# A change to a kernel

A Trainium2 kernel in raw Bass. Each change is traced through the code before it is run; then its result is given, and at the end why.

## The inputs

From the reference program:

~~~python
D_MODEL = 1024
BATCH = 1
SEQ = 256
DEPTH = 2
GRID_W = 64
CTX_LEN = 256
HEAD_DIM = 64
A_HEADS = 8
A_KV_HEADS = 2
B_HEADS = 8
NB_KH_MAX = 8
NB_KW = 16
C_HEADS = 16
C_KV_HEADS = 2
C_WINDOW = 128
Q_BLOCK = 128
D_FF = 2816
CONV_W = 3
ROPE_THETA = 10000.0
LN_EPS = 1e-5
RMS_EPS = 1e-6
NEG = -1e30
DN_ALPHA = (2 * DEPTH) ** 0.25
DN_BETA = (8 * DEPTH) ** -0.25
N_EVEN = (DEPTH + 1) // 2
N_ODD = DEPTH // 2
A_Q = A_HEADS * HEAD_DIM
A_KV = A_KV_HEADS * HEAD_DIM
B_W = B_HEADS * HEAD_DIM
EVEN_IN = A_Q + 2 * A_KV + 3 * B_W
EVEN_MIX = A_Q + B_W
C_Q = C_HEADS * HEAD_DIM
C_KV = C_KV_HEADS * HEAD_DIM
ODD_IN = C_Q + 2 * C_KV
ODD_MIX = C_Q
EPS = 1e-6
CONV_CH = 512
CONV_WIDTH = 31
N_HEADS = 8
V_DIM = 2 * HEAD_DIM
QK_W = N_HEADS * 2 * HEAD_DIM
ATTN_W = N_HEADS * V_DIM
ROPE_BASE = 10000.0
POOL_CH = 512
POOL_WINDOWS = (2, 4, 8, 16)
POOL_GROUP = POOL_CH // len(POOL_WINDOWS)
N_BRANCH = 3
D_FF_2 = -(-(8 * D_MODEL) // (3 * 256)) * 256
N_MOD = 6
COL_A = 0
def setup_inputs(seed=0):
    out = dict(first_inputs(seed))
    for name, value in second_inputs(seed + 1).items():
        if name != "x":
            out[name + "_2"] = value
    return out
def setup_inputs(seed=0):
    import zlib
    import numpy as np
    out = dict(_drawn_inputs(seed))
    spreads = {}
    factors = {'ctx': 4.601,
     'ada_b': 5.574,
     'ev_q_gain': 8.0,
     'ev_k_gain': 8.0,
     'ev_rpb': 8.0,
     'od_sink': 8.0,
     'ffn_conv_b': 8.0,
     'g_pre_mix_2': 6.291,
     'g_post_mix_2': 6.661,
     'b_gate_2': 8.0,
     'conv_b_2': 8.0,
     'conv_ln_g_2': 8.0,
     'conv_ln_b_2': 8.0,
     'lam_q1_2': 8.0,
     'lam_k1_2': 8.0,
     'lam_q2_2': 3.695,
     'lam_k2_2': 4.314,
     'subln_g_2': 8.0,
     'g_pre_ffn_2': 5.025,
     'g_post_ffn_2': 7.005}
    for name, (base, spread) in spreads.items():
        noise = np.random.default_rng([zlib.crc32(name.encode()), seed]).standard_normal(out[name].shape)
        drawn = base * np.exp(spread * noise) if base else spread * noise
        out[name] = __import__('jax').numpy.asarray(drawn.astype(out[name].dtype))
    for name, factor in factors.items():
        out[name] = (out[name] * factor).astype(out[name].dtype)
    return out
~~~

## The kernel

This version passes the check below. Parts that the changes do not touch are left out, as marked.

~~~python
from contextlib import ExitStack
import math
import numpy as np
import concourse.bass as bass
from concourse import mybir
F32 = mybir.dt.float32
F32R = mybir.dt.float32r
ALU = mybir.AluOpType
ACT = mybir.ActivationFunctionType
AX_X = mybir.AxisListType.X
P = 128
D = 1024
KC = D // P
S = 256
TOK = 2 * S
TT = TOK // P
HD = 64
FF = 2816
FC = FF // P
GRID_W = 64
# ... lines 21 to 36 left out
    at, out = 0, {}
# ... lines 38 to 41 left out
V1, NV1 = columns([("mod_b", 48), ("ln_g", 16), ("ln_b", 16), ("conv_w", 3 * 2 * FC), ("conv_b", 2 * FC),
# ... lines 43 to 53 left out
class Linear:
    def __init__(self, name, groups, tiles, n, emptied, kind="features", halved=True, source=None, first=0, skip=0):
        self.name, self.groups, self.tiles, self.n, self.kind, self.halved = name, groups, tiles, n, kind, halved
# ... lines 57 to 62 stand in the diff
    def halved_at(self, g):
        return self.halved
def plan_linears():
# ... lines 66 to 68 left out
    for l in range(2):
# ... lines 70 to 82 left out
        plan += [Linear(f"up1_{l}", 2 * FC, [8], n, "vector")]
# ... lines 84 to 87 left out
        else:
            plan += [Linear("down1_1", 8, DOWN, n, "scalar")]
    plan += [Linear(f"{k}_0_ctx", 8, [8], S, "scalar", source=f"{k}_0", first=S) for k in ("q", "v")]
    for l in range(2):
# ... lines 92 to 105 left out
        plan += [Linear(f"up2_{l}", 2 * FC, [8], n, ("scalar", "vector"))]
# ... lines 107 to 110 left out
        else:
            plan += [Linear("down2_1", 8, DOWN, n, "scalar")]
    slab, emptied, last, half = 0, {"scalar": 0, "vector": 0}, {0: None, 1: None}, 0
    for i, L in enumerate(plan):
        L.next = plan[i + 1] if i + 1 < len(plan) else None
        L.slab0, L.half0 = slab, half
        L.empty0 = dict(emptied)
        L.before = dict(last)
# ... lines 119 to 126 left out
SPARE = 11
def plan_spare():
    order, loads = {}, {}
    uses, last = [0] * SPARE, [0] * SPARE
    for parts, places in ((("1_1_0",), [("mix1_0", g, 3) for g in (4, 5, 6)] + [("mix1_0", 7, 2), ("up1_0", 3, 5)]),
                          (("2_1_0", "2_1_1"), [("merge_0", g, 1) for g in (5, 6, 7)] +
                           [("out_0", g, 2) for g in (4, 5, 6, 7)] + [("up2_0", 3, 21)]),
                          (("2_1_2",), [("merge_1", g, 1) for g in (5, 6, 7)] +
                           [("out_1", g, 2) for g in (4, 5, 6, 7)] + [("up2_1", 3, 5)])):
        slabs = iter([(part, k) for part in parts for k in range(16)])
        slot = 8
        for name, g, count in places:
            for _ in range(count):
                one = next(slabs)
                uses[slot] += 1
                order[one] = (len(order) + 1, slot, uses[slot], last[slot])
                last[slot] = len(order)
# ... lines 144 to 146 left out
def build(nc, T):
# ... lines 148 to 150 left out
    with ctx:
        def sem(name):
            return ctx.enter_context(nc.semaphore(name))
        bank = [ctx.enter_context(nc.psum_tensor(f"bank{i}", [P, 512], F32)) for i in range(8)]
# ... lines 155 to 159 left out
        def view(name, at, words, dt=F32):
            return nc.alloc_sbuf_tensor_at(name, [P, words], dt, offset=at)
        def sb(name, words):
            return view(name, region(words), words)
        R_H, R_L = region(KC * TOK), region(KC * TOK)
        R_1, R_2, R_C = region(24 * TOK), region(24 * TOK), region(8 * TOK)
        R_W, R_WH = region(RING * SLAB * P), region(RING * SLAB * P)
        X_ = sb("x", KC * TOK)
        BIG = view("big", R_1, 24 * TOK)
        QK_ = view("qk", R_2, 16 * TOK)
        VT_ = view("v_tokens", R_2 + 4 * 16 * TOK, TT * D)
        HF = view("h_space", R_H, KC * TOK)
        LF = view("l_space", R_L, KC * TOK)
        SC_ = view("conv_space", R_C, 8 * TOK)
        TMP_ = sb("tmp", 2 * TOK)
        RS_ = sb("rstd", TOK)
        raw = view("ring", R_W, RING * SLAB * P)
# ... lines 177 to 186 left out
        smax = sb("smax", NS)
        ssum = sb("ssum", NS)
        srec = sb("srec", NS)
        ssink = sb("ssink", NS)
        assert where[0] <= nc.sbuf_usable_end
        HH_, HL_ = view("h_high", R_H, KC * TOK, F32R), view("h_low", R_L, KC * TOK, F32R)
        FH_, FL_ = view("f_high", R_1, FC * TOK, F32R), view("f_low", R_2, FC * TOK, F32R)
# ... lines 194 to 204 stand in the diff
        spare = view("spare_slabs", R_1, SPARE * SLAB * P)
        VALUES1, VALUES2 = [SC[:, i, :] for i in range(2)], [G[:, 22 + i, :] for i in range(2)]
# ... lines 207 to 213 left out
        PW = S + 2 * POOL_PAD
        PADS = BIG[:, 0:12 * PW]
        PP = PADS[:, 0:8 * PW].rearrange("p (c s n) -> p c s n", c=4, s=2)
# ... lines 217 to 231 left out
        def vcol(layer, at, n=1):
            return vec[:, bass.ds(at + NV * (layer % 2), n)]
        first_landed = [sem(f"first_slab_landed{i}") for i in range(16)]
        first_rows, x_in = sem("first_mod_rows_done"), {0: sem("x_in0"), 2: sem("x_in2"), 4: sem("x_in4")}
        landed = [sem(f"slab_landed{i}") for i in range(RING)]
# ... lines 237 to 242 stand in the diff
        bias_in, lam_in = sem("bias_in"), sem("lam_in")
        silu_c, padded_clear, rows_clear, pick_ready = sem("silu_c_ready"), sem("padded_clear"), sem("mod_rows_clear"), sem("pick_ready")
# ... lines 245 to 264 left out
        hid_ready = sem("hidden_ready")
# ... lines 266 to 292 left out
        class At:
# ... lines 294 to 297 left out
            def full(self):
                return self.g * self.L.per + (self.L.per + self.L.slab0)
# ... lines 300 to 330 left out
        def turns(eng, L, body, ahead=None, between=None):
# ... lines 332 to 349 left out
        def begin(L, ahead, slabs=range(AHEAD_SLABS)):
# ... lines 351 to 354 left out
        def units_pair(qchunk, kchunk, chunk0, vcols, tiles, mask, sink, shared):
            out = []
            for c in range(8 if sink else 4):
                for qt in tiles:
# ... lines 359 to 362 left out
                    out.append(dict(
                        subs=[(G[rows, qchunk + c, qt * P:(qt + 1) * P], G[rows, kchunk + (0 if shared else c), keys])
                              for rows in halves],
                        T=keys.stop - keys.start, diff=False, sink=c if sink else None,
# ... lines 367 to 383 left out
        ATT = {
            "global": units_pair(0, 4, 0, 0, range(4), None, False, True),
            "near": units_pair(5, 9, 4, P, range(4), lambda h, qt: BIAS[:, h, qt, :], False, False),
            "window": units_pair(1, 0, 0, 0, range(2), lambda h, qt: MASKC[:, qt, :], True, True),
            "diff_0": units_diff(range(4)),
# ... lines 389 to 394 stand in the diff
            MODS[name] = (0, SC[:, 7, :], 0)
        for name in ("1_0_1", "1_0_2", "2_0_0"):
            MODS[name] = (0, SC[:, 6, :], 0)
# ... lines 398 to 411 left out
        for share, last in zip(TAP_SHARE, CONV_DONE):
            assert 3 * share["glu"] + 4 * share["p"] + 8 * share["q"] + 16 * share["kv"] + (last + 1) * share["gate"] >= 4 * (CONV_TAPS - 1)
        block = ctx.enter_context(nc.Block())
        @block.sync
        def _(sp):
# ... lines 417 to 421 left out
            for L in ORDER:
                w = T["w_" + L.source]
                def load(at):
                    for j in range(L.per):
                        n = at.g * L.per + (L.slab0 + j)
                        if not (isinstance(n, int) and n < RING):
                            sp.wait_ge(slab_done, n - (RING - 1))
# ... lines 429 to 438 left out
                        for one in SPARE_LOADS.get((L.name, at.g), ()) if isinstance(at.g, int) else ():
# ... lines 440 to 444 left out
                        if L.name == "ev_qk" and isinstance(n, int) and n == 1:
# ... lines 446 to 452 left out
        def _(pe):
            n = Tally()
            def linear(name, rhs, waits=(), extra=None, arriving=None, between=None):
# ... lines 456 to 458 left out
                def free(at):
                    if isinstance(at.g, int) and at.g < 2:
# ... lines 461 to 465 left out
                def slab(at, j):
                    if L.halved_at(at.u):
# ... lines 468 to 470 left out
                def tile(at, j, i, kc):
                    out = bank[at.u % 2][:, 0:L.n]
# ... lines 473 to 479 stand in the diff
                        ins = pe.matmul(out, wl[:, cols], high, start=False, stop=last)
                    else:
                        ins = pe.matmul(out, raw[:, cols], rhs(kc, at), start=first, stop=last)
                    if i == tiles - 1:
                        ins.then_inc(slab_done, 1)
                def arrived(kc):
                    pe.wait_ge(arriving[0], arriving[1] + kc + 1)
                def group(at):
                    opening = arriving is not None and isinstance(at.g, int) and at.g < 2
                    if opening and L.per == 1 and L.groups > 1:
# ... lines 490 to 495 left out
                        for kc in range(KC):
                            arrived(kc)
                            for one in pair:
                                tile(one, 0, kc, kc)
# ... lines 500 to 503 left out
                    kc = 0
                    for j in range(L.per):
                        slab(at, j)
                        for i in range(L.tiles_of(at.u, j)):
                            if opening and at.g == 0:
                                arrived(kc)
                            tile(at, j, i, kc)
                            kc += 1
# ... lines 512 to 523 left out
            def mod_slab(name, k):
# ... lines 525 to 528 left out
                mod_products(name, k, raw[:, at.slot(j):at.slot(j) + SLAB * P]).then_inc(slab_done, 1)
# ... lines 530 to 571 left out
            def value_turn(src, last, tiles):
                n["value"] += 1
                j = n["value"]
                pe.wait_ge(emptied["scalar"], last)
# ... lines 576 to 590 left out
            def attend(name):
# ... lines 592 to 612 left out
                def values(u):
# ... lines 614 to 617 left out
                    last = unit["T"] // P - 1
                    for t in range(last + 1):
                        for i, rows in enumerate(unit["rows"]):
                            p = probt[(sets * u + i) % len(probt)][:, t * P:(t + 1) * P]
                            if diff:
                                ins = pe.matmul(OUTB[:, 0:P], p, unit["v"][i][t], start=(t == 0), stop=(t == last))
                            else:
                                ins = pe.matmul(OUTB[rows, 0:P], unit["v"][i][t], p, start=(t == 0), stop=(t == last))
# ... lines 626 to 650 left out
            def coming():
                n["h"] += KC
                return h_ready, n["h"] - KC
            def of_h(w, first=0):
# ... lines 655 to 660 stand in the diff
            def seam_down(i):
                if i == 0:
# ... lines 663 to 684 left out
            for l in range(2):
                w = TOK if l == 0 else S
                if l == 0:
                    linear("ev_qk", of_h(TOK), arriving=coming())
# ... lines 689 to 703 left out
                else:
                    eq, ek = LIN["od_q"].empty0["scalar"], LIN["od_k"].empty0["scalar"]
                    def turn_chunks(chunks):
                        for j in chunks:
                            rope(G[:, j, 0:S], (emptied["scalar"], eq + j if j else ek + 1))
                    linear("od_q", of_h(S), chunk_ready(), between=seam_od)
                    linear("od_k", of_h(TOK), arriving=coming(), extra=lambda g: turn_chunks((1, 2)))
# ... lines 711 to 716 left out
                linear(f"mix1_{l}", lambda kc, at: (OH[:, kc, 0:w], OH[:, 8 + kc, 0:w]), arriving=coming())
# ... lines 718 to 723 left out
                else:
                    linear("k_0_ctx", of_h(S, S), chunk_ready(), between=seam_up)
# ... lines 726 to 732 stand in the diff
                    linear("down1_0_lat", of_f(S))
                    linear("down1_0_ctx", of_f(S, S), between=seam_down)
# ... lines 735 to 741 left out
            linear("q_0_ctx", of_h(S, S), extra=last_norm)
# ... lines 743 to 755 left out
            for l in range(2):
                w = TOK if l == 0 else S
                linear(f"glu_{l}", of_h(w), arriving=coming())
                linear(f"p_{l}", of_h(w))
                linear(f"q_{l}", of_h(S))
                eq, ek = (LIN[f"{k}_{l}"].empty0["scalar"] for k in ("q", "k"))
                linear(f"k_{l}", of_h(LIN[f"k_{l}"].n), extra=lambda g: rope(QK[:, g, 0:S], (emptied["scalar"], eq + g + 1)))
                values_by_token(f"v_{l}", VALUES2,
                                lambda g: rope(QK[:, 8 + g, 0:S], (emptied["scalar"], ek + g + 1)))
                for i in range(3):
                    linear(f"gate_{l}_{i}", of_h(w), extra=lambda g: conv_norm(8 * i + g, l, w))
                n["pool"] += 4
                linear(f"group_{l}", lambda kc, at: PM[:, at.g, 0:w], [(pool_ready, n["pool"])])
# ... lines 769 to 789 left out
                def branch_halves(kc, at):
                    c = 4 * (at.g % 2) + kc
                    return HH[:, c, 0:w], CL[:, c, 0:w]
                linear(f"branch_{l}", branch_halves, [(h_ready, halves - 4)], extra=head)
                for part in beside:
                    mod_turn(part)
                linear(f"merge_{l}", lambda kc, at: (OH[:, kc, 0:w], OH[:, 8 + kc, 0:w]), arriving=coming())
                for part in beside:
                    stored()
                linear(f"out_{l}", of_h(w), arriving=coming())
# ... lines 800 to 807 left out
                spare_slabs(part, range(2))
                square_stat(f"out_{l}", QK[:, 8:16, :], 3)
                spare_slabs(part, range(2, (15, 12)[l]))
# ... lines 811 to 823 stand in the diff
                    stored()
                    linear("down2_0_ctx", of_f(S, S))
                    linear("down2_0_lat", of_f(S), between=lambda i: bridge(i, S))
                    linear("k_1_ctx", of_h(S, S), arriving=coming(), between=lambda i: bridge(i, 0))
                    values_by_token("v_1_ctx", VALUES2, lambda g: bridge(8 + g, 0))
            square_stat("down2_1", O, 3)
        @block.scalar
        def _(act):
            n = Tally()
            def ahead(what):
                if what is None or not what[0].L.halved_at(what[0].u):
# ... lines 835 to 838 left out
                nc.scalar.copy(wh[:, cols], raw[:, cols]).then_inc(high_ready, 1)
            def products(name, body, between=None):
                turns(act, LIN[name], body, ahead, between)
            def copies(name, dst, scale=lambda g: False, after=None, between=None):
                L = LIN[name]
                def one(at):
                    act.wait_ge(slab_done, at.full())
# ... lines 846 to 850 left out
                    else:
                        ins = nc.scalar.copy(dst(at), src)
# ... lines 853 to 855 left out
                products(name, one, between)
            def values_by_token(name, spaces, beside=None, between=None):
                L = LIN[name]
                tiles, first = L.n // P, L.first // P
                def turned(c):
# ... lines 861 to 863 left out
                    nc.scalar.copy(VT[:, first:first + tiles, c * P:(c + 1) * P], src).then_inc(value_copied, 1)
                def one(at):
                    act.wait_ge(slab_done, at.full())
                    nc.scalar.copy(spaces[at.g % 2][:, 0:L.n], bank[at.u % 2][:, 0:L.n]).then_inc(emptied["scalar"], 1)
                    if beside is not None:
                        beside(at.g)
                    if at.g:
# ... lines 871 to 876 stand in the diff
                    act.wait_ge(first_rows, 1)
                elif (name, 15) in SPARE_ORDER:
                    act.wait_ge(spare_done, SPARE_ORDER[name, 15][0])
                else:
                    act.wait_ge(slab_done, At(LIN["mod" + name], 3, 1, None).full())
                nc.scalar.copy(space[:, 0:256], bank[b][:, 0:256]).then_inc(rows_copied, 1)
# ... lines 883 to 889 stand in the diff
                        ins = nc.scalar.activation(TMP[:, at.u % 2, s * S:s * S + S], bank[at.u % 2][:, i * S:i * S + S],
                                                   ACT.Copy, scale=MOD[:, k, bass.ds(at.g + (L.skip + gate), 1), s])
                    ins.then_inc(emptied["scalar"], 1)
                    if beside is not None:
                        beside(at.g)
                products(name, one, between)
# ... lines 896 to 906 left out
            def high(dst, src, count, w, ready=None):
                for c in range(count):
# ... lines 909 to 911 left out
                    nc.scalar.copy(dst(c)[:, 0:w], src(c)[:, 0:w]).then_inc(hh_ready, 1)
            def high_out(c):
                w = TOK if n["layer"] == 0 else S
                nc.scalar.copy(OH[:, c, 0:w], O[:, c, 0:w]).then_inc(hh_ready, 1)
            def modulate(l, k, kind, shift, ns, rooted, L=None, before=None):
                mine = range(ns) if rooted else range(ns - 1)
                for step in range(KC + 2):
# ... lines 919 to 938 left out
                    if c >= 0:
# ... lines 940 to 945 left out
                        nc.scalar.copy(HH[:, c, 0:ns * S], O[:, c, 0:ns * S]).then_inc(hh_ready, 1)
# ... lines 947 to 955 left out
                                     bias=vcol(vl, V1["ln_b"] + 8 * ln + c)).then_inc(x_ready, 1)
            def plain(name, y, sq, between=None):
# ... lines 958 to 964 stand in the diff
                products(name, one, between)
            def modulated(l, k, c, s):
# ... lines 967 to 971 left out
            def high_modulated(c, s):
# ... lines 973 to 975 left out
                nc.scalar.copy(HH[:, c, cols], O[:, c, cols]).then_inc(hh_ready, 1)
# ... lines 977 to 987 left out
            def seam_up_after(g):
                if g == 3:
                    root(3, S, 1.0 / D, 0)
                elif g in (5, 6):
                    chunks = range(4 * g - 20, 4 * g - 16)
                    modulated_seam(chunks, 0)
                    for c in chunks:
                        high_modulated(c, 0)
            def modulated_seam(chunks, s):
                cols = slice(s * S, s * S + S)
                for c in chunks:
# ... lines 999 to 1018 left out
            def seam_od_after(g):
                if g == 3:
                    root(7, S, 1.0 / D, 0, first=S)
                elif g in (5, 6):
                    chunks = range(4 * g - 20, 4 * g - 16)
# ... lines 1024 to 1026 left out
            def first_norm():
# ... lines 1028 to 1030 left out
                def high_normed(c):
# ... lines 1032 to 1036 left out
                    nc.scalar.copy(HH[:, c, :], O[:, c, :]).then_inc(hh_ready, 1)
# ... lines 1038 to 1050 left out
            def attend(name, finish, vl=0, opens=None):
# ... lines 1052 to 1071 left out
                def copy(u):
                    w = units[u]["T"]
                    for i in range(sets):
                        k = sets * u + i
                        act.wait_ge(tr_done, t0 + k + 1)
                        if u >= 2:
                            act.wait_ge(pv_done, u0 + u - 1)
                        nc.scalar.copy(probt[k % len(probt)][:, 0:w], bank[5 + k % 2][:, 0:w]).then_inc(pt_ready, 1)
# ... lines 1080 to 1108 left out
            for l in range(2):
# ... lines 1110 to 1165 left out
                def high_last(f, u, count):
                    act.wait_ge(prod_ready, count)
                    nc.scalar.copy(FH[:, bass.ds(f - 1, 1), 0:w], SC[:, u:u + 1, 0:w]).then_inc(fh_ready, 1)
                def conv3(at):
                    f, first = at.over(2), isinstance(at.g, int) and at.g < 2
                    act.wait_ge(slab_done, at.full())
                    if not (isinstance(at.g, int) and at.g < 4):
                        act.wait_ge(hid_ready, f + (n["hid"] - 1))
# ... lines 1174 to 1245 left out
            for l in range(2):
                w, ns = (TOK, 2) if l == 0 else (S, 1)
                def gate_half(at):
                    if at.u % 2 == 0:
                        act.wait_ge(slab_done, at.full())
# ... lines 1251 to 1260 left out
                def gate(first, i):
                    def one(at):
                        act.wait_ge(slab_done, at.full())
# ... lines 1264 to 1273 left out
                def scaled(at):
                    act.wait_ge(slab_done, at.full())
# ... lines 1276 to 1288 left out
                def high_branch(first):
                    for c in range(first, first + 4):
                        nc.scalar.copy(HH[:, c, 0:w], SC[:, c, 0:w]).then_inc(hh_ready, 1)
# ... lines 1292 to 1304 left out
                def scaled_head(at):
# ... lines 1306 to 1309 left out
                    nc.scalar.activation(OH[:, h, 0:w], bank[2 + h % 2][:, 0:w], ACT.Copy,
# ... lines 1311 to 1313 left out
                products(f"branch_{l}", scaled_head)
                def merged(at):
                    act.wait_ge(merge_step, n["merge"] + 8 + at.g + 1)
                    nc.scalar.copy(HH[:, at.g, 0:w], G[:, at.g, 0:w]).then_inc(hh_ready, 1)
                products(f"merge_{l}", merged)
# ... lines 1319 to 1326 left out
                L = LIN[f"up2_{l}"]
# ... lines 1328 to 1331 left out
                    mod_copy("2_1_1")
                def high_hidden(f, u, count):
                    act.wait_ge(emptied["vector"], count)
# ... lines 1335 to 1342 stand in the diff
                        if not (isinstance(at.g, int) and at.g < 2):
                            high_hidden(f, (at.u + 2) % 4, f + at.L.empty0["vector"])
                products(f"up2_{l}", silu_half)
                high_hidden(FC, 2, L.empty0["vector"] + FC)
                n["hid"] += FC
                plain(f"down2_{l}", HS, O)
# ... lines 1349 to 1359 left out
        def _(dve):
# ... lines 1361 to 1363 left out
            def ahead(what):
                if what is None or not what[0].L.halved_at(what[0].u):
                    return
                at, j = what
                dve.wait_ge(high_ready, at.halved(j))
                cols = slice(at.slot(j), at.slot(j) + at.L.tiles_of(at.u, j) * P)
# ... lines 1370 to 1375 stand in the diff
                V = (V1, V2)[block - 1]
                n["mod"] += 1
                dve.wait_ge(mod_turned, n["mod"])
# ... lines 1379 to 1381 left out
                for s in range(2):
                    src = columns_of(name).rearrange("p (j s) -> p j s", s=2)[:, :, s]
                    ins = v.tensor_tensor(MOD[:, k, rows, s], src, vcol(l, V["mod_b"] + 16 * i, 16), ALU.add)
# ... lines 1385 to 1387 left out
                for kind, j, gain in ((0, 8, "g_pre_mix"), (2, 16, "g_post_mix"), (1, 32, "g_pre_ffn"), (3, 40, "g_post_ffn")):
                    if not rows.start <= j < rows.stop:
                        continue
                    for s in range(2):
                        src, dst = MOD[:, k, j:j + 8, s], MD[:, kind, :, s]
                        if block == 1:
                            if kind < 2:
                                own.inc(v.tensor_scalar(dst, src, 1.0, None, ALU.add))
                            if (l, kind) in ((0, 1), (1, 0)) or (l, kind, s) == (1, 1, 0):
# ... lines 1397 to 1400 left out
                                own.inc(v.tensor_tensor(MD[:, 3, :, s], MD[:, 3, :, s], MOD[:, k, shift:shift + 8, s], ALU.add))
                        elif kind < 2:
                            own.inc(v.scalar_tensor_tensor(dst, src, 1.0, vcol(l, V[gain], 8), ALU.add, ALU.mult))
# ... lines 1404 to 1412 left out
            def modulate(l, k, kind, shift, ns, rooted, L=None, before=None):
                lag = 2 if before is not None else 0
                w = ns * S
                for step in range(KC + lag + 2):
# ... lines 1417 to 1419 left out
                    if 0 <= c < KC:
                        if rooted:
                            ins = v.tensor_tensor(O[:, c, 0:w], X[:, c, 0:w], RS_[:, 0:w], ALU.mult)
                        else:
# ... lines 1424 to 1428 left out
                            ins = v.tensor_scalar(O[:, c, cols], X[:, c, cols], MDS[:, l, kind, c, ns - 1:ns],
                                                  MOD[:, k, shift + c, ns - 1:ns], ALU.mult, ALU.add)
# ... lines 1431 to 1434 left out
                    if c >= 0:
                        n["hh"] += 1
                        dve.wait_ge(hh_ready, n["hh"])
                        v.tensor_tensor(HL[:, c, 0:w], O[:, c, 0:w], HH[:, c, 0:w].bitcast(F32),
                                        ALU.subtract).then_inc(h_ready, 1)
            def residual(name, beside=None, between=None):
# ... lines 1441 to 1446 stand in the diff
                    if beside is not None:
                        beside(at.g)
                products(name, one, between)
                n["row"] += L.groups
                dve.wait_ge(row_ready, n["row"])
            def centre(buf, chunks, w, scale):
                n["stat"] += 1
                dve.wait_ge(stat_done, n["stat"])
                for c in range(chunks):
                    v.scalar_tensor_tensor(buf[:, c, 0:w], bank[2][:, 0:w], -scale, buf[:, c, 0:w], ALU.mult,
                                           ALU.add).then_inc(cent_ready, 1)
                n["cent"] += chunks
                dve.wait_ge(cent_ready, n["cent"])
            def centre_seam(first, s, b):
# ... lines 1461 to 1464 left out
                for c in range(first, first + 4):
                    v.scalar_tensor_tensor(X[:, c, cols], bank[b][:, 0:S], -1.0 / D, X[:, c, cols], ALU.mult,
                                           ALU.add).then_inc(cent_ready, 1)
# ... lines 1468 to 1513 left out
            def low_modulated(c, s):
# ... lines 1515 to 1517 left out
                v.tensor_tensor(HL[:, c, cols], O[:, c, cols], HH[:, c, cols].bitcast(F32), ALU.subtract).then_inc(h_ready, 1)
# ... lines 1519 to 1522 left out
            def post_norm(l, k, y, chunks, s):
# ... lines 1524 to 1526 left out
                for i, c in enumerate(chunks):
                    own.wait(own.n - len(chunks) + 1 + i)
                    v.scalar_tensor_tensor(X[:, c, cols], y[:, c, cols], MDS[:, l, k, c, s:s + 1], X[:, c, cols],
                                           ALU.mult, ALU.add).then_inc(x_ready, 1)
                n["x"] += len(chunks)
            def first_norm():
# ... lines 1533 to 1537 left out
                for c in range(KC + 2):
                    if c < KC:
                        n["norm"] += 1
                        v.tensor_tensor(X[:, c, :], X[:, c, :], RS_[:, :], ALU.mult).then_inc(norm_ready, 1)
                        if c % 2 == 0:
                            dve.wait_ge(norm_ready, n["norm"])
                            v.tensor_scalar(O[:, c, cols], X[:, c, cols], MDS[:, 0, 2, c, 1:2], MDS[:, 0, 3, c, 1:2],
                                            ALU.mult, ALU.add).then_inc(t_ready, 1)
# ... lines 1546 to 1550 left out
            def rope(chunk):
# ... lines 1552 to 1556 left out
                v.tensor_tensor(chunk, chunk, t, ALU.add).then_inc(rope_done, 1)
# ... lines 1558 to 1560 left out
            def attend(name, lam=None, finish=None, opens=None):
# ... lines 1562 to 1580 left out
                def normalise(u):
# ... lines 1582 to 1596 left out
                    v.scalar_tensor_tensor(p1, p1, r1, p0, ALU.mult, ALU.add).then_inc(pr_ready, 1)
# ... lines 1598 to 1632 left out
            v.tensor_tensor(pick[:, :].rearrange("p (g h s) -> p g h s", g=4, h=2), quarters[:, 0, 0:4], quarters[:, 1, 0:4],
                            ALU.add).then_inc(pick_ready, 1)
# ... lines 1635 to 1641 left out
            for l in range(2):
                own.link(v.tensor_tensor(LAM[:, l, 0:2, :], LAM[:, l, 0:2, :], LAM[:, l, 2:4, :], ALU.mult))
                v.tensor_reduce(small[:, 2 + 2 * l:4 + 2 * l], LAM[:, l, 0:2, :], AX_X, ALU.add).then_inc(lam_ready, 1)
# ... lines 1645 to 1650 left out
            for l in range(2):
                w, ns = (TOK, 2) if l == 0 else (S, 1)
                n["layer"] = l
                if l == 0:
# ... lines 1655 to 1658 left out
                    def head_norm(at):
                        g = at.g
                        for h in range(2 * g, min(2 * g + 2, 8)):
                            v.tensor_tensor(BIAS[:, h, :, :], BIAS[:, h, :, :], MASKB, ALU.add).then_inc(bias_ready, 1)
# ... lines 1663 to 1708 left out
                def low_last(f, u, count):
                    dve.wait_ge(fh_ready, count)
                    v.tensor_tensor(FL[:, bass.ds(f - 1, 1), 0:w], SC[:, u:u + 1, 0:w],
                                    FH[:, bass.ds(f - 1, 1), 0:w].bitcast(F32), ALU.subtract).then_inc(hid_ready, 1)
                def conv3(at):
# ... lines 1714 to 1716 left out
                    v.scalar_tensor_tensor(y[:, :, 1:S], u[:, :, 0:S - 1], vcol(l, at.g + V1["conv_w"]),
                                           y[:, :, 1:S], ALU.mult, ALU.add).then_inc(tap_left, 1)
                    dve.wait_ge(tap_left, at.g + (n["tap"] + 1))
                    v.scalar_tensor_tensor(y[:, :, 0:S - 1], u[:, :, 1:S], vcol(l, at.g + (V1["conv_w"] + 4 * FC)),
                                           y[:, :, 0:S - 1], ALU.mult, ALU.add).then_inc(emptied["vector"], 1)
# ... lines 1722 to 1781 left out
            for l in range(2):
                w, ns = (TOK, 2) if l == 0 else (S, 1)
                minus_lam = small[:, 10 + l:11 + l]
                def unit(at):
                    if at.u % 2:
                        i = at.g // 2
                        dve.wait_ge(slab_done, at.full())
                        dve.wait_ge(*At(at.L, at.g - 1, (at.g - 1) % 4, None).emptied())
                        v.tensor_tensor(U[:, i, 0:ns, CONV_PAD:CONV_PAD + S], streams(bank[1][:, 0:w], ns),
                                        streams(TMP[:, i % 2, 0:w], ns), ALU.mult).then_inc(emptied["vector"], 1)
# ... lines 1792 to 1796 left out
                def first_tap(c):
                    dve.wait_ge(emptied["vector"], LIN[f"glu_{l}"].empty0["vector"] + c + 1)
                    v.tensor_scalar(cvs(c), U[:, c, 0:ns, 0:S], vcol(l, V2["conv_w"] + c * CONV_TAPS),
                                    vcol(l, V2["conv_b"] + c), ALU.mult, ALU.add).then_inc(tap_done, 1)
# ... lines 1801 to 1851 left out
                def low_merged(c):
                    low(lambda _: HL[:, c, :], lambda _: G[:, c, :], lambda _: HH[:, c, :], 1, w)
                def gate_product(at, c, space):
                    dve.wait_ge(slab_done, at.full())
# ... lines 1856 to 1861 left out
                    v.tensor_tensor(m, m, t, ALU.add).then_inc(merge_step, 1)
                def low_head(h):
                    n["hh"] += 1
                    dve.wait_ge(hh_ready, n["hh"])
                    v.scalar_tensor_tensor(OH[:, 8 + h, 0:w], bank[2 + h % 2][:, 0:w], small[:, 12:13],
                                           OH[:, h, 0:w].bitcast(F32), ALU.mult, ALU.subtract).then_inc(h_ready, 1)
# ... lines 1868 to 1872 left out
                products(f"branch_{l}", branch)
# ... lines 1874 to 1881 left out
                products(f"merge_{l}", merge)
                low_merged(7)
                n["merge"] += 16
                products(f"out_{l}")
                inverse(w)
                for c in range(KC + 1):
                    if c < KC:
                        own.inc(v.tensor_tensor(QK[:, c, 0:w], QK[:, c, 0:w], RS_[:, 0:w], ALU.mult))
                    if c:
                        own.wait(own.n - 1 if c < KC else own.n)
                        for s in range(ns):
                            cols = slice(s * S, s * S + S)
                            ins = v.scalar_tensor_tensor(X[:, c - 1, cols], QK[:, c - 1, cols], MDS[:, l, 2, c - 1, s:s + 1],
                                                         X[:, c - 1, cols], ALU.mult, ALU.add)
# ... lines 1896 to 1902 left out
                def low_last(f, u, count):
                    dve.wait_ge(fh_ready, count)
                    v.tensor_tensor(FL[:, bass.ds(f - 1, 1), 0:w], SC[:, u:u + 1, 0:w],
# ... lines 1906 to 1915 stand in the diff
                products(f"up2_{l}", hidden)
                low_last(FC, 2, n["fh"] + FC)
                n["fh"] += FC
# ... lines 1919 to 1925 stand in the diff
                    for c in range(4, KC):
                        low_modulated(c, 1)
                    products("k_1_ctx", between=lambda i: bridge(i, 0))
                    products("v_1_ctx", between=lambda i: bridge(8 + i, 0))
# ... lines 1930 to 1935 left out
        def _(pool):
# ... lines 1937 to 1947 left out
            wide = rpb.shape[2] // GRID_W
            for h in range(8):
                for qt in range(2):
                    for r in range(2):
                        row = 2 * qt + r
                        src = bass.AP(rpb.tensor, (h * 15 + 7 - row) * GRID_W * wide + wide // 2,
                                      [[wide - 1, GRID_W], [GRID_W * wide, 4], [1, GRID_W]])
                        dst = BIAS[GRID_W * r:GRID_W * r + GRID_W, h, qt, :].rearrange("p (k c) -> p k c", k=4)
                        pool.dma_start(dst, src).then_inc(bias_in, 16)
            def sum_rows(l, first):
# ... lines 1958 to 1960 left out
                own.link(g.tensor_tensor(acc, X[:, 0, 0:w], X[:, 1, 0:w], ALU.add))
                for c in range(2, KC - 1):
                    pool.wait_ge(row_ready, first + c + 1)
                    ins = g.tensor_tensor(acc, acc, X[:, c, 0:w], ALU.add)
# ... lines 1965 to 1967 left out
            def sum_squares(name, sq):
                L = LIN[name]
                acc = sq[:, 0, 0:L.n]
                for c in range(1, KC - 1):
                    pool.wait_ge(emptied["scalar"], L.empty0["scalar"] + c + 1)
                    ins = g.tensor_tensor(acc, acc, sq[:, c, 0:L.n], ALU.add)
# ... lines 1974 to 2035 left out
            for l in range(2):
# ... lines 2037 to 2040 left out
                for i in range(4):
                    pool.wait_ge(emptied["scalar"], L.empty0["scalar"] + i + 1)
                    src, width, last = PP[:, i, 0:ns, :], PW, 1
                    for d in range(i + 1):
# ... lines 2045 to 2047 left out
                        src, last = dst, 2 * last
# ... lines 2049 to 2078 left out
def kernel(**inputs):
# ... lines 2080 to 2117 left out
    for l in range(2):
# ... lines 2119 to 2124 left out
        wide = lambda v: np.broadcast_to(v, (P, v.shape[-1]))
# ... lines 2126 to 2136 left out
        for i, first in enumerate(GATES):
# ... lines 2138 to 2173 left out
    first = np.clip(col - 8, 0, GRID_W - 16)
# ... lines 2175 to 2189 left out
~~~

## The check

Each version is built for the chip and then run in the instruction-level simulator with its race detector on. The run must end, and the outputs must be finite and agree with the reference within bounds. A version can fail by a data race, a semaphore race, a deadlock, NaN or inf, wrong values, a read of memory that it has not written, or a refusal by the build. The simulator fills memory that was never written with NaN and refuses most reads of bytes that still belong to an earlier tile.

## Change 1, to the kernel above

~~~diff
--- before.py
+++ after.py
@@ -57,6 +57,7 @@
         self.emptied = emptied if isinstance(emptied, tuple) else (emptied, emptied)
         self.per = len(tiles)
         self.source, self.first, self.skip = source or name, first, skip
+        self.packed = name in ("down1_1", "up2_1", "down2_1")
         self.step = 8 if name.startswith("branch") else RING if self.per == 1 else 2
     def tiles_of(self, g, j):
         return self.tiles[j]
@@ -194,11 +195,13 @@
         OHL = view("o_halves", R_2, 16 * TOK, F32R)
         CL_ = view("conv_low", R_C, 8 * TOK, F32R)
         wh, wl = view("w_high", R_WH, RING * SLAB * P, F32R), view("w_low", R_W, RING * SLAB * P, F32R)
+        HB_, FB_ = view("h_halves", R_H, 2 * KC * TOK, F32R), view("f_halves", R_1, 48 * TOK, F32R)
         def chunks(t, c):
             return t[:, :].rearrange("p (c n) -> p c n", c=c)
         X, QK, G, SC = chunks(X_, KC), chunks(QK_, 16), chunks(BIG, 24), chunks(SC_, 8)
         HH, HL, FH, FL, OH = chunks(HH_, KC), chunks(HL_, KC), chunks(FH_, FC), chunks(FL_, FC), chunks(OHL, 16)
         HS, O, CL = chunks(HF, KC), chunks(LF, KC), chunks(CL_, 8)
+        HB, FB = (t[:, :].rearrange("p (h c n) -> p h c n", h=2, c=c) for t, c in ((HB_, KC), (FB_, 24)))
         CV, PM = SC[:, 0:4, :], SC[:, 4:8, :]
         TMP = chunks(TMP_, 2)
         FIRST = view("first_slabs", R_1, 16 * SLAB * P)
@@ -237,6 +240,7 @@
         slab_done = sem("slab_done")
         spare_landed = [sem(f"spare_slab_landed{i}") for i in range(SPARE)]
         spare_done = sem("spare_slab_done")
+        moved, summed = sem("packed_half_moved"), sem("packed_halves_summed")
         emptied = {"scalar": sem("banks_emptied_by_scalar"), "vector": sem("banks_emptied_by_vector")}
         act_step, dve_step, pool_step = sem("act_step"), sem("dve_step"), sem("pool_step")
         const_in, cvec_in, vec_in, mask_in, ctx_in = sem("const_in"), sem("cvec_in"), sem("vec_in"), sem("mask_in"), sem("ctx_in")
@@ -389,6 +393,9 @@
             "diff_1": units_diff(range(2)),
         }
         AHEAD = 2
+        SUMS = {"down1_1": 0, "up2_1": KC - 2, "down2_1": KC + 2 * FC - 4}
+        def side_by_side(at):
+            return at.L.packed and not (isinstance(at.g, int) and at.g < 2)
         MODS = {"2_0_1": (1, TMP[:, 0, :], 5), "2_0_2": (1, TMP[:, 1, :], 6),
                 "1_1_0": (5, SC[:, 7, :], 5), "2_1_1": (5, SC[:, 6, :], 5)}
         for name in ("1_1_1", "1_1_2"):
@@ -473,7 +480,16 @@
                     tiles = L.tiles_of(at.u, j)
                     cols = slice(at.slot(j) + i * P, at.slot(j) + (i + 1) * P)
                     first, last = kc == 0, j == L.per - 1 and i == tiles - 1
-                    if L.halved_at(at.u):
+                    if side_by_side(at):
+                        both = rhs(kc, at)
+                        wide = bank[at.u % 2][:, 0:2 * L.n]
+                        if first:
+                            pe.matmul(wide, wh[:, cols], both, start=True, stop=False)
+                            pe.matmul(out, wl[:, cols], both[:, 0, :], start=False, stop=False)
+                        else:
+                            pe.matmul(out, wl[:, cols], both[:, 0, :], start=False, stop=False)
+                            ins = pe.matmul(wide, wh[:, cols], both, start=False, stop=last)
+                    elif L.halved_at(at.u):
                         high, low = rhs(kc, at)
                         pe.matmul(out, wh[:, cols], high, start=first, stop=False)
                         pe.matmul(out, wh[:, cols], low, start=False, stop=False)
@@ -655,6 +671,14 @@
                 return lambda kc, at: (HH[:, kc, first:first + w], HL[:, kc, first:first + w])
             def of_f(w, first=0):
                 return lambda kc, at: (FH[:, kc, first:first + w], FL[:, kc, first:first + w])
+            def both_h(kc, at):
+                if not side_by_side(at):
+                    return HH[:, kc, 0:S], HL[:, kc, 0:S]
+                return HB[:, :, kc, 0:S]
+            def both_f(kc, at):
+                if not side_by_side(at):
+                    return FH[:, kc, 0:S], FL[:, kc, 0:S]
+                return FB[:, :, kc, 0:S]
             def stored():
                 n["mod"] += 1
                 pe.wait_ge(mod_stored, n["mod"])
@@ -726,7 +750,7 @@
                 linear(f"up1_{l}", of_h(w), arriving=coming())
                 if l == 0:
                     mod_turn("1_1_0")
-                linear(f"down1_{l}", of_f(w), arriving=(hid_ready, n["hid"]))
+                linear(f"down1_{l}", both_f if l == 1 else of_f(w), arriving=(hid_ready, n["hid"]))
                 n["hid"] += FC
                 if l == 0:
                     stored()
@@ -811,13 +835,13 @@
                 stat(lambda c: QK[:, 8 + c, 0:w], KC, w, sq_ready, 3, out_norm)
                 if l == 0:
                     spare_slabs("2_1_1", range(5, 16))
-                linear(f"up2_{l}", of_h(w), arriving=coming())
+                linear(f"up2_{l}", both_h if l == 1 else of_h(w), arriving=coming())
                 if l == 0:
                     mod_turn("2_1_0")
                     mod_turn("2_1_1")
                 else:
                     stored()
-                linear(f"down2_{l}", of_f(w), arriving=(hid_ready, n["hid"]))
+                linear(f"down2_{l}", both_f if l == 1 else of_f(w), arriving=(hid_ready, n["hid"]))
                 n["hid"] += FC
                 if l == 0:
                     stored()
@@ -871,6 +895,12 @@
                         turned(at.g - 1)
                 products(name, one, between)
                 turned(L.groups - 1)
+            def full(at, summed_too=True):
+                act.wait_ge(slab_done, at.full())
+                if side_by_side(at):
+                    nc.scalar.copy(TMP[:, at.u % 2, S:TOK], bank[at.u % 2][:, S:TOK]).then_inc(moved, 1)
+                    if summed_too:
+                        act.wait_ge(summed, at.g + (SUMS[at.L.name] - 1))
             def mod_copy(name):
                 b, space, _ = MODS[name]
                 if name == "1_0_0":
@@ -883,7 +913,7 @@
             def gated(name, k, gate, mine, beside=None, between=None):
                 L = LIN[name]
                 def one(at):
-                    act.wait_ge(slab_done, at.full())
+                    full(at)
                     if L.skip or not (isinstance(at.g, int) and at.g < 2):
                         act.wait_ge(row_ready, at.g + (n["row"] - 1))
                     for i, s in enumerate(mine):
@@ -958,7 +988,7 @@
                 L = LIN[name]
                 cols = slice(L.first, L.first + L.n)
                 def one(at):
-                    act.wait_ge(slab_done, at.full())
+                    full(at)
                     src, c = bank[at.u % 2][:, 0:L.n], at.g + L.skip
                     nc.scalar.copy(y[:, c, cols], src)
                     nc.scalar.activation(sq[:, c, cols], src, ACT.Square).then_inc(emptied["scalar"], 1)
@@ -1335,8 +1365,10 @@
                     nc.scalar.copy(FH[:, bass.ds(f - 1, 1), 0:w], SC[:, u:u + 1, 0:w]).then_inc(fh_ready, 1)
                 def silu_half(at):
                     f = at.over(2)
+                    if at.u % 2 and side_by_side(at):
+                        full(at, False)
                     if at.u % 2 == 0:
-                        act.wait_ge(slab_done, at.full())
+                        full(at)
                         if not (isinstance(at.g, int) and at.g < 4):
                             act.wait_ge(hid_ready, f + (n["hid"] - 1))
                         nc.scalar.activation(SC[:, at.u, 0:w], bank[0][:, 0:w], ACT.Silu).then_inc(emptied["scalar"], 1)
@@ -1370,6 +1402,10 @@
                 v.tensor_tensor(wl[:, cols], raw[:, cols], wh[:, cols].bitcast(F32), ALU.subtract).then_inc(low_ready, 1)
             def products(name, body=None, between=None):
                 turns(dve, LIN[name], body, ahead, between)
+            def add_halves(at):
+                dve.wait_ge(moved, at.g + (SUMS[at.L.name] - 1))
+                out = bank[at.u % 2][:, 0:S]
+                v.tensor_tensor(out, out, TMP[:, at.u % 2, S:TOK], ALU.add).then_inc(summed, 1)
             def mod_store(name):
                 block, l, i = (int(x) for x in name.split("_"))
                 k = 2 * (block - 1) + l
@@ -1441,6 +1477,8 @@
                 L = LIN[name]
                 cols = slice(L.first, L.first + L.n)
                 def one(at):
+                    if side_by_side(at):
+                        add_halves(at)
                     dve.wait_ge(*at.emptied())
                     xs = X[:, at.g + L.skip if L.skip else at.g, cols]
                     v.scalar_tensor_tensor(xs, xs, ALPHA, TMP[:, at.u % 2, cols], ALU.mult, ALU.add).then_inc(row_ready, 1)
@@ -1906,10 +1944,15 @@
                                     FH[:, bass.ds(f - 1, 1), 0:w].bitcast(F32), ALU.subtract).then_inc(hid_ready, 1)
                 def hidden(at):
                     f = at.over(2)
+                    if side_by_side(at):
+                        add_halves(at)
                     if at.u % 2:
                         if not (isinstance(at.g, int) and at.g < 2):
                             low_last(f, (at.u + 1) % 4, f + n["fh"])
-                        dve.wait_ge(slab_done, at.full())
+                        if side_by_side(at):
+                            dve.wait_ge(summed, at.g + (SUMS["up2_1"] - 1))
+                        else:
+                            dve.wait_ge(slab_done, at.full())
                         dve.wait_ge(emptied["scalar"], f + (at.L.empty0["scalar"] + 1))
                         v.tensor_tensor(SC[:, at.u - 1, 0:w], bank[1][:, 0:w], SC[:, at.u - 1, 0:w],
                                         ALU.mult).then_inc(emptied["vector"], 1)
@@ -1919,7 +1962,7 @@
                 if l == 0:
                     mod_store("2_1_0")
                     mod_store("2_1_1")
-                products(f"down2_{l}")
+                products(f"down2_{l}", lambda at: add_halves(at) if side_by_side(at) else None)
                 if l == 0:
                     products("down2_0_ctx")
                     products("down2_0_lat", between=lambda i: bridge(i, 1))
~~~

### Trace

1. Hunks in order.
- `packed` marks down1_1, up2_1 and down2_1.
- `HB_` is a view of `2 * KC * TOK` words at R_H. `FB_` is a view of `48 * TOK` words at R_1. Both are F32R and get four-dimensional forms.
- Semaphores `moved` and `summed` are new.
- `SUMS` and `side_by_side` give running counts and the condition g >= 2.
- The PE tile writes `wide = bank[at.u % 2][:, 0:2 * L.n]`, with `both_h` and `both_f` as operands.
- ScalarE gets `full`, which copies PSUM columns 256:512 into `TMP[:, at.u % 2, S:TOK]`. It is used in gated, plain and silu_half.
- VectorE gets `add_halves`, used in residual, hidden and down2. One slab_done wait in `hidden` becomes a wait on `summed`.

2. Do the views name the right bytes? `R_H, R_L = region(KC * TOK), region(KC * TOK)` are consecutive regions of 8*512 words. HB half 0 is therefore HH and half 1 starts at R_L, which is HL. R_1 and R_2 are 24*512 words each. FB uses c=24, so half 1 begins at R_2, where FL begins. FH and FL have 22 chunks, kc runs 0 to 21, and chunks 22 and 23 are never read. This relies on `region` packing without gaps; its body is left out, but all sizes are multiples of 2 KiB. The existing FIRST view of R_1 does not settle it. VT at R_2 stays inside its own region. No new space is taken.

3. Products for g=2 of up2_1, n=256, kc=0: wide with start=True writes wh*high into columns 0:256 and wh*low into 256:512, then wl*high goes on 0:256. For kc=1..7, wl*high comes first, then wide with `stop=last`. Left half plus right half is wh*high + wl*high + wh*low, the same three terms as before. The wide matmul is first and covers all 512 columns, so nothing stale is added. One output is 512 fp32, exactly one bank, and the moving operand is 512 wide, which is the limit.

4. Is `ins` always bound at `ins.then_inc(slab_done, 1)`? The first branch does not assign it, but it runs only at kc=0, i=0. up2_1 has 8 tiles in a slab, so i=7 assigns it. The values of DOWN are left out; 22 tiles over its slabs make a first slab of one tile unlikely. In the other order the last instruction is the wide one, so the increment follows all products of the slab in PE order.

5. Can the shapes be refused? The rhs is [128, 2, 256] with two steps in the free dimension, and the output is [128, 512] contiguous. Element counts match at 512. Partitions come from dim 0 in both. Whether the builder wants equal ranks is not shown, which leaves a small risk.

6. Operand arrival. `opening` covers g=0 and 1 with `arrived(kc)`, so the PE has met all 8 (or 22) counts before g=2. h_ready and hid_ready are incremented by the low halves, each made after its high half. Chunks read through HB or FB are therefore complete. Groups 0 and 1 take the old pair form in `both_h` and `both_f` and the old branch in `tile`, under the same predicate.

7. Counts. down1_1: g=2 waits for 2-1=1, g=7 for 6. up2_1: base 6, g=2 waits for 7, g=43 for 48. down2_1: base 8+44-4=48, g=2 waits for 49, g=7 for 54. Increments of `moved` number 6, 42 and 6: in up2_1, even g goes through `full(at)` and odd g through `full(at, False)`. Increments of `summed` match: residual 6, hidden 42 (called before the parity test), down2 6. All agree, and each semaphore is raised by one engine only.

8. Bank hand-over in down1_1, g=2: ScalarE waits slab_done, copies the right half, raises moved to 1 and waits summed >= 1. VectorE waits moved >= 1, reads and writes bank 0 columns 0:256, and raises summed. ScalarE then reads the bank and raises emptied. The two engines are never on the bank together. PE's g=4 needs emptied for g=2, so it follows both. The left half is written in fp32, and add_halves has one PSUM input and one SBUF input, which is legal on VectorE.

9. Bank hand-over in up2_1, g=3 (bank 1): ScalarE only copies. VectorE adds, then meets `dve.wait_ge(summed, 8)`, which also covers its own read-after-write, then multiplies and raises emptied vector. The removed slab_done wait is carried by moved, since ScalarE raised it after that same wait. PE's g=5 is held by emptied vector, so the ScalarE copy is also finished.

10. Does a later copy overwrite the TMP half before VectorE reads it? The copy for g+2 follows slab_done for g+2, which follows emptied for g, which follows summed for g, for both parities. gated writes TMP columns 0:256 in layer 1 and residual reads the same ones, so the right halves are free. Pool's `acc` in sum_rows is left out. It lives through the residual turns, and in layer 0 those use both TMP chunks in full, so `acc` cannot sit there in the passing kernel. plain uses HS and O.

11. Cycle through ScalarE's new wait on VectorE? Both engines use the same `turns` with their own `ahead`, so the order of preparation and body is common. VectorE's wait on high_ready for a slab ahead of body g meets a copy that ScalarE issued before its body g. In up2_1 at g=2f ScalarE waits summed for g; VectorE has already passed g=2f-1, whose needs (fh_ready f-1, scalar emptied f) come from ScalarE's turn 2f-2. At g=2f+1 VectorE first waits moved, supplied by ScalarE after its turn 2f. That turn's high_hidden needs vector count f, given at 2f-1. Then low_last needs fh_ready f, given in turn 2f. No circle appears. For the last pair, g=42 and 43, the closing high_hidden(FC) needs count 22, given at 43.

12. down2_1 formerly had no VectorE body. It now waits moved inside the turns, whose slabs must already be halved for that group. ScalarE's body waits slab_done at the same place, so the schedule already provides this. The bodies of `turns` and `begin` are left out, but nothing printed distinguishes the engines.

13. Weighing: counts, bank ownership, TMP reuse and view bytes all close. The riskiest new access is VectorE rewriting a PSUM bank that ScalarE and PE also use; it is closed by `dve.wait_ge(moved, ...)` on one side and `act.wait_ge(summed, ...)` with the emptied counts on the other. What remains is the unseen builder view of a two-piece moving operand and the omitted bodies. The forecast is that the version passes.

Verdict before the run: it passes the check (chance of passing: 82 in 100).

### Result

The version read memory that it had not written, or went out of bounds.

~~~text
RuntimeError: Attempt to read data for sbuf tensor f_halves_81 (id: 38) accessed memory that's potentially conflicting with
  - f_high_74 (line 162, 
~~~

## Trying a fix

The message, cut after `(line 162,`, says that a read through `f_halves_81` (id 38) met bytes held by `f_high_74`. `both_f` first reads `FB[:, :, kc, 0:S]` at group 2 of down1_1. Those bytes were written through `FH` and `FL`, views of the separately named `f_high` and `f_low`. Step 2 proved that the addresses agree, but the simulator also tracks which tensor owns the bytes. The line that creates `HB_, FB_` set this off. `HB` has the same slip: up2_1 would read through `h_halves` what `h_high` and `h_low` wrote. A repair must give writers and readers one tensor. Slicing the four half names out of the two wide views does that at the definitions and leaves every writer as it stands.

~~~diff
--- before.py
+++ after.py
@@ -191,10 +191,10 @@
         ssink = sb("ssink", NS)
         assert where[0] <= nc.sbuf_usable_end
-        HH_, HL_ = view("h_high", R_H, KC * TOK, F32R), view("h_low", R_L, KC * TOK, F32R)
-        FH_, FL_ = view("f_high", R_1, FC * TOK, F32R), view("f_low", R_2, FC * TOK, F32R)
+        HB_, FB_ = view("h_halves", R_H, 2 * KC * TOK, F32R), view("f_halves", R_1, 48 * TOK, F32R)
+        HH_, HL_ = HB_[:, 0:KC * TOK], HB_[:, KC * TOK:2 * KC * TOK]
+        FH_, FL_ = FB_[:, 0:FC * TOK], FB_[:, 24 * TOK:(24 + FC) * TOK]
         OHL = view("o_halves", R_2, 16 * TOK, F32R)
         CL_ = view("conv_low", R_C, 8 * TOK, F32R)
         wh, wl = view("w_high", R_WH, RING * SLAB * P, F32R), view("w_low", R_W, RING * SLAB * P, F32R)
-        HB_, FB_ = view("h_halves", R_H, 2 * KC * TOK, F32R), view("f_halves", R_1, 48 * TOK, F32R)
         def chunks(t, c):
             return t[:, :].rearrange("p (c n) -> p c n", c=c)
~~~

Each packed operand is now read through the tensor that wrote it, `f_halves` or `h_halves`, at unchanged addresses and with no new space or semaphore count. `chunks` accepts a slice, as the `PADS` rearrangement suggests. Two risks remain: the simulator may judge the strided read by its whole span, including chunks 22 and 23, and the first run stopped before any wide product or addition of halves was tested. The counts and bank hand-overs close on paper, so passing is more likely. Chance of passing: 77 in 100.

The patched version passed the check.

The run confirms that one tensor per pair satisfies the ownership check, and the wide products, the added halves and the counts passed with it. It was not run on a chip. The patch only quiets the check: addresses, instructions and waits stay as they were. Nothing of the change is given up. The `HB` hunk was not tested alone. That left-out lines write the halves through these same names was an assumption, which the pass supports. Step 2 did not prove that the addresses agree, as the try says: for the second halves that rests on `region` packing without gaps, and its body is left out, so the unchanged addresses of `HL` and `FL` rest on it too.

## Why change 1 failed

The check's text gives the deciding rule: most reads of bytes that still belong to an earlier tile are refused, and the message shows it applied to two tensors placed on the same bytes. Before the change `of_h` and `of_f` read the halves through `HH`, `HL`, `FH` and `FL`, the names under which they were written. A chip sees only addresses, and the waits on `hid_ready` order the writes before the read, so likely only the checker objects.

The trace in hindsight. Step 2 went wrong. It asked "Do the views name the right bytes?" and closed once half 1 of `FB` fell on R_2. It assumed that equal addresses make a second view readable. The diff shows `FB_` made with its own name, every printed write of these halves going to `FH` or `FL`, and only `both_f` reading `FB`.

Step 6 repeated the slip: it proved that the high and low halves are complete in time, and called the chunks "read through HB or FB" complete without asking under which name they were written. It also said that g=0 and g=1 are both covered by `arrived(kc)`; the printed path that loops over `L.per` slabs calls it only under `opening and at.g == 0`, which does no harm, since g=0 already waits for every chunk. Step 13 carried the slip forward in its claim that the view bytes "all close".

Step 4 called a first slab of one tile "unlikely" without the values of `DOWN`. That did not close the question of `ins`; the patched version settles it, since an unbound `ins` would have stopped the build. It also settles the doubt of step 5 about the shapes.

The counts of step 7 recount correctly: 6, 42 and 6 increments, with last waits of 6, 48 and 54. The patched version showed no second fault.

To carry over. When a change adds a second `view` over bytes written through another named view, check that the last write of the bytes before each read went through the same tensor as the read, where slices of one tensor count as that tensor; for most reads, matching addresses and correct semaphores do not satisfy this simulator.
